# A change to a kernel

A Trainium2 kernel in Tile. Each change is traced through the code before it is run; then its result is given, and at the end why.

## The inputs

From the reference program:

~~~python
D_MODEL = 2048
BATCH = 1
SEQ = 256
DEPTH = 2
N_MEM = 256
NUM_MIXERS = 2
N_A = (DEPTH + 1) // 2
N_B = DEPTH // 2
MIX_WIDTH = (3 * D_MODEL) // 4
XA_HEADS = 4
XA_WIDTH = D_MODEL - MIX_WIDTH
XA_DIM = XA_WIDTH // XA_HEADS
HGRN_HEAD_DIM = 128
HGRN_HEADS = MIX_WIDTH // HGRN_HEAD_DIM
GLA_HEADS = 4
GLA_KEY_WIDTH = MIX_WIDTH // 2
GLA_DK = GLA_KEY_WIDTH // GLA_HEADS
GLA_DV = MIX_WIDTH // GLA_HEADS
GLA_GATE_RANK = 16
GLA_GATE_NORMALIZER = 16.0
CHUNK = 64
D_FF = ((8 * D_MODEL // 3 + 255) // 256) * 256
EPS = 1e-6
HGRN_IN = 4 * MIX_WIDTH + XA_WIDTH
GLA_IN = 2 * GLA_KEY_WIDTH + 2 * MIX_WIDTH + GLA_GATE_RANK + XA_WIDTH
kernel_name = "hgrn2_gla_interleaved_memxattn_trunk"
_drawn_inputs = setup_inputs
def setup_inputs(seed: int = 0) -> dict:
    key = jax.random.key(seed)
    ks = jax.random.split(key, 20)
    f32 = jnp.float32
    def nrm(k, shape, scale):
        return jax.random.normal(k, shape, f32) * scale
    def gain(k, shape):
        return 1.0 + 0.02 * jax.random.normal(k, shape, f32)
    return {
        "x": jax.random.normal(ks[0], (BATCH, SEQ, D_MODEL), f32),
        "mem": jax.random.normal(ks[1], (BATCH, N_MEM, D_MODEL), f32),
        "norm_mix": gain(ks[2], (DEPTH, D_MODEL)),
        "norm_ffn": gain(ks[3], (DEPTH, D_MODEL)),
        "norm_mem": gain(ks[4], (D_MODEL,)),
        "norm_final": gain(ks[5], (D_MODEL,)),
        "hgrn_w_in": nrm(ks[6], (N_A, D_MODEL, HGRN_IN), D_MODEL ** -0.5),
        "hgrn_lb_logits": nrm(ks[7], (N_A, MIX_WIDTH), 0.5),
        "hgrn_onorm": gain(ks[8], (N_A, HGRN_HEAD_DIM)),
        "gla_w_in": nrm(ks[9], (N_B, D_MODEL, GLA_IN), D_MODEL ** -0.5),
        "gla_w_gk": nrm(ks[10], (N_B, GLA_GATE_RANK, GLA_KEY_WIDTH), GLA_GATE_RANK ** -0.5),
        "gla_b_gk": nrm(ks[11], (N_B, GLA_KEY_WIDTH), 0.01),
        "gla_onorm": gain(ks[12], (N_B, GLA_DV)),
        "w_mem_kv": nrm(ks[13], (DEPTH, D_MODEL, 2 * XA_WIDTH), D_MODEL ** -0.5),
        "w_out": nrm(ks[14], (DEPTH, D_MODEL, D_MODEL), D_MODEL ** -0.5),
        "w_gate_up": nrm(ks[15], (DEPTH, D_MODEL, 2 * D_FF), D_MODEL ** -0.5),
        "w_down": nrm(ks[16], (DEPTH, D_FF, D_MODEL), D_FF ** -0.5),
    }
def setup_inputs(seed=0):
    import zlib
    import numpy as np
    out = dict(_drawn_inputs(seed))
    spreads = {}
    factors = {'norm_ffn': 2.727,
     'norm_mem': 8.0,
     'norm_final': 7.528,
     'hgrn_onorm': 4.132,
     'gla_b_gk': 25.355,
     'gla_onorm': 40.937}
    for name, (base, spread) in spreads.items():
        noise = np.random.default_rng([zlib.crc32(name.encode()), seed]).standard_normal(out[name].shape)
        drawn = base * np.exp(spread * noise) if base else spread * noise
        out[name] = __import__('jax').numpy.asarray(drawn.astype(out[name].dtype))
    for name, factor in factors.items():
        out[name] = (out[name] * factor).astype(out[name].dtype)
    return out
~~~

## The kernel

This version passes the check below. Parts that the changes do not touch are left out, as marked.

~~~python
from contextlib import ExitStack
import numpy as np
import concourse.bass as bass
import concourse.tile as tile
from concourse import mybir
from concourse._compat import with_exitstack
F32 = mybir.dt.float32
F32R = mybir.dt.float32r
BF16 = mybir.dt.bfloat16
U8 = mybir.dt.uint8
AF = mybir.ActivationFunctionType
ALU = mybir.AluOpType
AX = mybir.AxisListType
P = 128
T = 256
NT = T // P
D = 2048
KT = D // P
NQ = KT // 4
MIX = 1536
XA = 512
XH = 4
DFF = 5632
GR = 16
DK = 192
DV = 384
# ... lines 27 to 31 left out
def trunk_kernel(ctx: ExitStack, tc: tile.TileContext, x, mem, norm_mix, norm_ffn, norm_mem,
# ... lines 33 to 35 left out
    const = ctx.enter_context(tc.tile_pool(name="const", bufs=1))
    wts = ctx.enter_context(tc.tile_pool(name="wts", bufs=1))
    away = ctx.enter_context(tc.tile_pool(name="away", bufs=1, space=bass.MemoryType.DRAM))
    opp = ctx.enter_context(tc.tile_pool(name="opp", bufs=8))
    work = ctx.enter_context(tc.tile_pool(name="work", bufs=1))
    small = ctx.enter_context(tc.tile_pool(name="small", bufs=4))
    psum = ctx.enter_context(tc.tile_pool(name="psum", bufs=8, space=bass.MemoryType.PSUM))
# ... lines 43 to 49 left out
    for q, tg in enumerate(("F", "K", "Q", "sc")):
        mtok.append(work.tile([P, NT, 512], F32, tag=tg, name=f"mtok{q}"))
# ... lines 52 to 54 left out
    mrow = work.tile([P, P], F32, tag="T", name="mrow")
    nc.gpsimd.memset(mrow, 0.0)
    nc.sync.dma_start(out=mrow[0:KT, :], in_=norm_mem.rearrange("(k p) -> k p", p=P))
    prow = work.tile([P, P], F32, tag="scx", name="prow")
# ... lines 59 to 84 left out
    def load_params():
# ... lines 86 to 97 left out
        maskf = work.tile([P, NT, len(LEVELS) + 1, 64], F32, tag="Q", name="maskf")
# ... lines 99 to 130 left out
    pe, ve, ac = Engine(nc.tensor), Engine(nc.vector), Engine(nc.scalar)
    def here():
        return [(e, e.last) for e in (ve, ac)]
# ... lines 134 to 137 left out
    waiting = []
    def due(key, work):
        waiting.append((key, len(waiting), work))
        waiting.sort(key=lambda w: w[0])
# ... lines 142 to 150 left out
    def square_sum(src, acc, name):
        junk = work.tile([P, 512], BF16, tag="junk", name=f"junk_{name}")
        ac.activation(out=junk[:, 0:src.shape[1]], in_=src, func=AF.Square, accum_out=acc)
    class Quad:
# ... lines 155 to 159 left out
        def put(self, k, n, ps, gain=None):
            ho = self.h[:, k:k + n, :].rearrange("p k t -> p (k t)")
            lo = self.l[:, k:k + n, :].rearrange("p k t -> p (k t)")
            if gain is None:
                ac.activation(out=ho, in_=ps, func=AF.Copy)
                ve.tensor_tensor(out=lo, in0=ps, in1=ho.bitcast(F32), op=ALU.subtract)
            else:
                ac.activation(out=ho, in_=ps, func=AF.Copy, scale=gain)
# ... lines 168 to 177 left out
    def turns(ps, srcs, by=None):
# ... lines 179 to 181 left out
    def make_quad(quad, src, gains, same=False, parts=range(2), back=False):
# ... lines 183 to 191 left out
    def later(*pieces):
        pending.extend(pieces)
# ... lines 194 to 203 left out
    def side(shape, name):
        return wts.tile(shape, F32, tag="parts", name=name, bufs=6)
    def new_raw():
        i = n_w[0]
        n_w[0] += 1
        return i, wts.tile([P, 4, 512], F32, tag="raw", name=f"raw{i}", bufs=3)
    def split(src, name, by=2, turned=False, between=None):
        if isinstance(src, list):
            both = wts.tile([P, 2, 2, 512], F32R, tag="parts", name=f"parts{name}", bufs=6)
            for k in (1, 0):
                hi = both[:, 0, k:k + 1, :]
                ac.activation(out=hi, in_=src[k], func=AF.Copy, scale=-1.0)
# ... lines 216 to 221 left out
        if n == 1:
            both = wts.tile([P, 2, 1, 512], F32R, tag="part", name=f"parts{name}", bufs=2)
        else:
            both = wts.tile([P, 2, 2, 512], F32R, tag="parts", name=f"parts{name}", bufs=6)
        for k in range(0, n, by):
            j = min(k + by, n)
            if turned:
                hi = both[:, 0, k:j, 0:m]
                ac.activation(out=hi, in_=src[:, k:j, :], func=AF.Copy, scale=-1.0)
# ... lines 231 to 233 left out
            ac.copy(out=both[:, 0, k:j, 0:m], in_=src[:, k:j, :])
            low = (nc.gpsimd if free_port else ve).tensor_tensor(
                out=both[:, 1, k:j, 0:m], in0=src[:, k:j, :], in1=both[:, 0, k:j, 0:m].bitcast(F32), op=ALU.subtract)
            if free_port:
                tc.add_manual_dep(low.ins, free_port.pop(0), mybir.DependencyInfo(
# ... lines 239 to 241 left out
        i, raw = new_raw()
# ... lines 243 to 247 left out
    def project(quads, order, w, c0, n, name, parts=None, prep=None, by_tile=None, onto=None, key=None):
        parts = parts or [(0, n)]
        ps = [[mm_ps(f"{name}_{i}_{t}") for t in range(NT)] for i in range(len(parts))]
        if by_tile is None:
            groups = [([qi], range(NT)) for qi in range(len(order))]
        else:
            groups = [(range(len(order)), [t]) for t in range(NT)]
        got = {}
        for qis, ts in groups:
            for qi in qis:
                q = order[qi]
                if prep:
                    prep(q)
                if qi not in got:
                    got[qi] = weights(w, 4 * q, 4, c0, n)
                    if key is not None:
                        mark(key + qi)
                if onto and qi == 0:
                    for t in ts:
                        ac.copy(out=ps[0][t], in_=onto(t))
                for k, (hi, lo) in enumerate(got[qi]):
                    if key is None and (k == 2 or (k == 0 and qi > 0)):
                        step()
                    first = qi == 0 and k == 0 and not onto
                    last = qi == len(order) - 1 and k == 3
                    for t in ts:
                        xh, xl = quads[q].x(k, t)
                        for i, (o, m) in enumerate(parts):
                            acc = ps[i][t][:, 0:m]
                            free = dict(skip_group_check=True) if onto else {}
                            pe.matmul(acc, xh, hi[:, o:o + m], start=first, stop=False, **free)
                            pe.matmul(acc, xh, lo[:, o:o + m], start=False, stop=False, **free)
                            pe.matmul(acc, xl, hi[:, o:o + m], start=False, stop=last, **free)
            if by_tile is not None:
                by_tile(ts[0], ps[0][ts[0]])
        return ps if len(parts) > 1 else ps[0]
    PAIRS = "SSSSSOSB"
    HOMES = (("hq", "hq"),) * 4 + (("F", "K"), ("T", "sc"), ("Q", None), ("v", "gate"))
    FACTORS = {"S": ("x10", "x00", "x01", "x11", "s", "d0", "u", "z"), "O": ("x10", "x00", "x01", "x11", "d0", "d1"),
               "B": ("x10", "x00", "x01", "x11", "s", "d0", "u", "z", "d1")}
    class Forms:
        def __init__(self, p, name):
# ... lines 290 to 293 left out
            if tl is None:
                both = work.tile([P, 2, n, P], F32R, tag=th, name=f"{name}hl")
                self.h, self.l = both[:, 0], both[:, 1]
            else:
                pool = opp if th == "hq" else work
# ... lines 299 to 304 left out
        def put(self, ps, gains):
            g = work.tile([P, 8, P], F32, tag="stg", name=f"{self.name}g", bufs=2)
            for k in range(2):
                ac.activation(out=g[:, 2 * k:2 * k + 2, :], in_=ps[:, 2 * k * P:(2 * k + 2) * P].rearrange(
                    "p (a t) -> p a t", t=P), func=AF.Copy, scale=gains[k])
            tt = ve.tensor_tensor
            def parts(i, j, n):
                ac.copy(out=self.h[:, i:i + n, :], in_=g[:, j:j + n, :])
# ... lines 313 to 328 left out
    def load_apart(w, p, c1):
        both = work.tile([P, 1, 512], F32, tag="scx", name=f"T{n_w[0]}_{p}")
# ... lines 331 to 334 left out
    def load_pair(raw, w, p, c0, c1, n, kind, fed):
# ... lines 336 to 341 left out
        if kind == "S" and fed:
            rows = column(w, p, c1, n)
            if fed is True:
# ... lines 345 to 347 left out
        if kind == "S" and fed:
# ... lines 349 to 351 left out
    def seven(i, raw, fed, between=None, b00=None, ahead=None):
        n = raw.shape[2]
        tt = ve.tensor_tensor
        apart = fed if fed and fed is not True else None
# ... lines 356 to 362 left out
        if not fed:
            tt(out=raw[:, 1, :], in0=raw[:, 1, :], in1=raw[:, 2, :], op=ALU.add)
        if fed and begun:
# ... lines 366 to 369 left out
        if not (fed and begun):
# ... lines 371 to 386 left out
    class Pair:
        MORE = ("s", "d0", "u", "z")
        def __init__(self, name, more):
            self.main = opp.tile([P, 2, 4, P], F32R, tag="hq", name=f"{name}x")
# ... lines 391 to 399 left out
        def put(self, ps, gains):
            v = ps.rearrange("p (a t) -> p a t", t=P)
            if self.more is None:
                for k in range(2):
                    a = slice(2 * k, 2 * k + 2)
                    ac.activation(out=self.main[:, 0, a, :], in_=v[:, a, :], func=AF.Copy, scale=gains[k])
# ... lines 406 to 408 left out
            g = work.tile([P, 8, P], F32, tag="stg", name=f"{self.name}g", bufs=2)
            for k in range(2):
                a = slice(2 * k, 2 * k + 2)
                ac.activation(out=g[:, a, :], in_=v[:, a, :], func=AF.Copy, scale=gains[k])
            further(g)
            for part, j in ((self.main, 0), (self.more, 4)):
                ac.copy(out=part[:, 0], in_=g[:, j:j + 4, :])
                ve.tensor_tensor(out=part[:, 1], in0=g[:, j:j + 4, :], in1=part[:, 0].bitcast(F32), op=ALU.subtract)
    class Pairs:
        def __init__(self, a, b):
            self.pairs = a, b
        def x(self, k, t):
            return self.pairs[k // 2].x(k % 2, t)
    class More:
        def __init__(self, quad, j, tag, name):
            self.x = lambda k, t: quad.x(2 * j + k, t)
            a = slice(2 * j, 2 * j + 2)
            g = work.tile([P, 8, P], F32, tag="stg", name=f"{name}g", bufs=2)
# ... lines 427 to 429 left out
            self.more = (opp if tag == "hq" else work).tile([P, 2, 4, P], F32R, tag=tag, name=f"{name}m")
            ac.copy(out=self.more[:, 0], in_=g[:, 4:8, :])
# ... lines 432 to 440 left out
    def project_two(pairs, plan, w, c0, c1, n, name, give, view=lambda ps: ps, onto=None, prep=None, behind=None,
                    base=0, fed=True):
# ... lines 443 to 461 left out
        def early():
            l, r = give()
            out.extend((l(0), l(1), r(0), r(1)))
            s0, s1, e1, e0 = out
            ac.copy(out=s0, in_=view(ps[1][:, 0:n]))
# ... lines 467 to 475 left out
        def come(at):
            i, raw = new_raw()
            if i == 0:
                load_pair(raw, w, order[at], c0, c1, n, plan[at], fed)
            if prep:
                prep(at)
            if i > 0:
                load_pair(raw, w, order[at], c0, c1, n, plan[at], fed)
            return i, raw
        def ahead(at):
            i, raw = come(at)
            came.append((i, raw, split(raw[:, 0:1, 0:n], f"{i}a")[0]))
        for at, (p, kind) in enumerate(zip(order, plan)):
            i, raw, b00 = came.pop() if came else (*come(at), None)
            if kind == "S":
                more = (lambda: ahead(at + 1)) if plan[at + 1:at + 2] == "S" else None
                args = seven, i, raw[:, :, 0:n], fed, None, b00, more
                todo = held(behind, *args) if behind else args[0](*args[1:])
                last = at == plan.rindex("S")
                for b in (1, 6, 7, 5, 2, 4, 3) if last else (3, 2, 1, 6, 7, 5, 4):
                    product(b, pairs[p].get(todo[b][0]), todo[b][1])
# ... lines 497 to 505 left out
            for k, (lf, rt) in enumerate(((b00, b01), (b10, b11))):
                step()
                for b, t, right_factor in ((2, 0, lf), (4, 1, lf), (8, 1, rt), (3, 0, rt)):
                    if b == 8 and len(pending) > MANY:
                        step()
                    product(b, pairs[p].x(k, t), right_factor)
        for to, b in zip(out, (2, 4, 3, 8)):
            add(to, b, to)
    def project_halves(forms, kinds, order, w, c0, c1, name, key, keep, apart):
# ... lines 515 to 533 left out
        def ahead(at):
            if at < len(order) and kinds[order[at]] == "S":
                i, raw = come(at)
                came.append((i, raw, split(raw[:, 0:1, :], f"{i}a")))
        for at, p in enumerate(order):
# ... lines 539 to 547 left out
            else:
# ... lines 549 to 552 left out
                if kind == "O":
                    todo.append([(2, "x01", b10), (5, "x11", b11), (4, "x11", b10), (3, "d1", b11)])
                else:
# ... lines 556 to 558 left out
                    todo.append([(2, "x01", b10), (3, "x01", b11), (7, "x11", b11), (4, "x11", e1)])
# ... lines 560 to 566 left out
    def h_quad(hq, q, gain, ss, name, queue=later, sevens=SEVEN):
        for t in range(NT):
            square_sum(h[:, t, q * 512:(q + 1) * 512], ss[:, t, q:q + 1], f"{name}{q}{t}")
        def turn():
            both = []
            for p in (2 * q, 2 * q + 1):
                both.append(Pair(f"{name}{p}", p < sevens))
                ps = transposes([lambda t, c=(2 * p + k) * P: h[:, t, c:c + P] for k in range(2)], f"tp_{name}{p}", True)
                both[-1].put(ps, [gain[:, 2 * p + k:2 * p + k + 1] for k in range(2)])
            hq[q] = Pairs(*both)
            hq.setdefault("pairs", {}).update({2 * q: both[0], 2 * q + 1: both[1]})
# ... lines 578 to 596 left out
    def new_ss(name):
        return small.tile([P, NT, NQ], F32, tag="hss", name=name)
# ... lines 599 to 603 left out
    def more_of(quads, p, tag, name, behind=None):
        pairs = quads["pairs"]
        pairs[p] = held(behind, More, quads[p // 2], p % 2, tag, name) if behind else More(quads[p // 2], p % 2, tag, name)
    def quad_pairs(quads):
        quads["pairs"] = {p: Half(quads, p) for p in range(len(PAIRS))}
    memq = {}
    quad_pairs(memq)
    def prep_mem(at):
        if at == 2:
            begun.extend(here())
# ... lines 614 to 616 left out
        if q not in seen:
# ... lines 618 to 628 left out
            for p in (2 * q, 2 * q + 1):
                if f"{p}S" in MEM[0]:
                    later(None, lambda p=p: more_of(memq, p, "hq", f"mem{p}"))
# ... lines 632 to 634 left out
    def mem_scale():
        mss = small.tile([P, NT, 4], F32, tag="mss", name="mss", bufs=1)
        for q in range(NQ):
            for t in range(NT):
                if q == 0:
                    ac.hold = dict(begun)[ac]
                square_sum(mtok[q][:, t, :], mss[:, t, q:q + 1], f"m{q}{t}")
        mred = small.tile([P, NT], F32, tag="mred", name="mred", bufs=1)
# ... lines 643 to 645 left out
    for l in range(2):
        kv = side([P, 2, XH * T], f"kv{l}")
        kT.append(kv[:, 0, :].rearrange("p (h t) -> p h t", t=T))
        vm.append(kv[:, 1, :].rearrange("p (m c) -> p m c", c=XA))
        ks = work.tile([P, NT, XA], F32, tag="stg", name=f"ks{l}", bufs=2)
        project_two(memq["pairs"], MEM[l], w_mem_kv[l], 0, XA, XA, f"m{l}",
                    lambda: [lambda t: ks[:, t, :], lambda t: vm[l][:, t, :]], prep=prep_mem if l == 0 else None)
        if l == 0:
            later(*[lambda p=p: more_of(memq, p, "hq", f"mem{p}") for p in range(len(PAIRS))
# ... lines 655 to 657 left out
            hq, ss, first_turns = {}, new_ss("ss_x"), []
            for q in range(NQ):
                h_quad(hq, q, g_mix[0], ss, "hx", later if q > 1 else first_turns.append)
        for d in (ks, vm[l]):
            for t in range(NT):
                ac.activation(out=d[:, t, :], in_=d[:, t, :], func=AF.Copy, scale=rm[:, t:t + 1])
# ... lines 664 to 670 left out
    def attention(l, ps, r, yq):
        xs = work.tile([P, NT, XA], F32, tag="stg", name=f"xs{l}", bufs=2)
        for t in range(NT):
            for c0, src in ps[t]:
                ac.activation(out=xs[:, t, c0:c0 + src.shape[1]], in_=src, func=AF.Copy, scale=r[:, t:t + 1])
        scale = float(P) ** -0.5
        st = {}
        def turn_queries():
            st["xT"] = xT = work.tile([P, XH, T], F32, tag="Q", name=f"xT{l}")
# ... lines 680 to 682 left out
        def softmax(t):
            xT = st["xT"]
            prob = st["prob", t] = work.tile([P, XH, T], F32, tag="FK"[t], name=f"prob{l}{t}")
            mx, nb, sm, rs = [small.tile([P, XH], F32, tag=tg, bufs=2, name=f"{tg}{l}{t}") for tg in ("mx", "nb", "sm", "rs")]
            for j in range(2):
# ... lines 688 to 693 left out
                ve.tensor_scalar(out=nb[:, 2 * j:2 * j + 2], in0=mx[:, 2 * j:2 * j + 2],
                                        scalar1=-scale, scalar2=None, op0=ALU.mult)
                for i in range(2):
                    c = 2 * j + i
                    ac.activation(out=prob[:, c, :], in_=sp[:, i * T:(i + 1) * T], func=AF.Exp,
                                         scale=scale, bias=nb[:, c:c + 1], accum_out=sm[:, c:c + 1])
# ... lines 700 to 703 left out
        def turn_probs(m):
            pT = st["pT", m] = work.tile([P, XH, T], F32, tag=("T", "sc")[m], name=f"pT{l}{m}")
# ... lines 706 to 709 left out
        def mix():
            quad = yq[3] = Quad("tq", f"y{l}_3")
# ... lines 712 to 721 left out
    def decays(st, F, name):
        n = F.shape[2]
        tots = work.tile([P, n * T], F32, tag="T", name=f"T{name}")
        st["T"] = {1: F.rearrange("p t n c -> p (t n c)")}
        at = 0
# ... lines 727 to 732 left out
    def put_queries(st, Q, banks, scale):
        n, ns = 2, Q.shape[3]
        tq, tp, c = ns * P, n * P, (2, n * P // 2)
        for j, ps in enumerate(banks):
            ac.activation(out=at(Q, j * n * P, (tq + 1, NT), c), in_=at(ps, 0, (tp + 1, NT), c), func=AF.Copy, scale=scale)
        for j, ps in enumerate(banks):
            ve.scalar_tensor_tensor(out=at(Q, j * n * P + 1, (tq - 1, NT), c), in0=at(ps, 1, (tp - 1, NT), c), scalar=scale,
                                    in1=at(st["T"][2], j * n * P // 2, (tq // 2, NT), (1, n * P // 2)),
                                    op0=ALU.mult, op1=ALU.mult)
        for j, ps in enumerate(banks):
            ac.activation(out=at(Q, (ns * NT + j * n) * P + 2, (tq - 2, NT), (4, n * P // 4), (1, 2)),
                          in_=at(ps, 1, (tp - 1, NT), (4, n * P // 4), (2, 2)), func=AF.Copy, scale=scale)
    def pack(st, m, home):
        n = st["K"].shape[2]
        nb = n * P // (2 * m)
        ac.copy(out=at(home, 0, (m, NT), (2 * m, nb), (1, m)), in_=at(st["K"], 0, (n * P + m, NT), (2 * m, nb), (1, m)))
        st["keys"] = home
    def first_keys(st, name):
        pack(st, 1, work.tile([P, st["K"].shape[2], P], F32, tag="scx", name=f"k1{name}"))
    def gated_scores(st, heads, name):
# ... lines 753 to 779 left out
        def even_diagonal():
            sc = st["sc"] = work.tile([P, ng, P], F32, tag="sc", name=f"sc{name}")
# ... lines 782 to 786 left out
        def pairs():
# ... lines 788 to 805 left out
        def across():
            scx = st["scx"] = work.tile([P, nh, P], F32, tag="scx", name=f"scx{name}")
# ... lines 808 to 811 left out
            ac.copy(out=scx.rearrange("p a t -> p (a t)"), in_=px[:, 0:nh * P])
        return [even_diagonal, None, pairs, None, lambda: level(2), lambda: level(3), None, lambda: level(4),
# ... lines 814 to 821 left out
    def hgrn_group(w, g, hq, r, yq):
        st = {}
        def stages(plan, *what):
            dst = []
            def give():
                for c0, name, func in what:
                    tag, bufs = ("stg", 2) if name in "fq" else (name, 1)
                    dst.append(work.tile([P, NT, 512], F32, tag=tag, name=f"{name}s{g}", bufs=bufs))
                return [lambda t, d=d: d[:, t, :] for d in dst]
            (ca, na, fa), (cb, nb, fb) = what
            project_two(hq["pairs"], plan, w, ca + 512 * g, cb + 512 * g, 512, f"h{na}{g}", give)
            for d, (c0, name, func) in zip(dst, what):
                for t in range(NT):
                    ac.activation(out=d[:, t, :], in_=d[:, t, :], func=func, scale=r[:, t:t + 1])
            return dst
        def turn_f():
            F = work.tile([P, NT, 4, P], F32, tag="F", name=f"F{g}")
            K = st["K"] = work.tile([P, NT, 4, P], F32, tag="K", name=f"K{g}")
# ... lines 840 to 849 left out
        def turn_q():
            Q = st["Q"] = work.tile([P, 2, NT, 4, P], F32, tag="Q", name=f"Q{g}")
            put_queries(st, Q, [by_tiles([lambda t, c=2 * j + i: qs[:, t, c * P:(c + 1) * P] for i in range(2)], f"tq{g}{j}")
                                for j in range(2)], 1.0)
        def read():
            for t in range(NT):
# ... lines 856 to 862 left out
                for a in range(4):
                    c = slice(a * P, (a + 1) * P)
                    ve.scalar_tensor_tensor(out=gate[:, t, c], in0=po[:, c], scalar=ro[:, a:a + 1],
                                                   in1=gate[:, t, c], op0=ALU.mult, op1=ALU.mult)
        def turn_y():
            yq[g] = make_quad(Quad("tq", f"y0_{g}"), lambda k, t: gate[:, t, k * P:(k + 1) * P], lambda k: g_ho, same=True, back=True)
        fs, qs = stages("----SSS-", (MIX, "f", AF.Sigmoid), (0, "q", AF.Silu))
        later(None, None, turn_f, turn_q, None, None, *gated_scores(st, [[0], [1], [2], [3]], f"h{g}"))
        v, gate = stages("----SSS-" if g < 2 else "----SS--", (2 * MIX, "v", AF.Copy), (3 * MIX, "gate", AF.Silu))
        later(*([None, None, read, None, turn_y] if g < 2 else [read, None, turn_y]))
    def hgrn(hq, scale, yq):
        w = hgrn_w_in[0]
        later(*first_turns)
        got = []
        ps = project(hq, (2, 3, 0, 1), w, 4 * MIX, XA, "hx", prep=lambda q: q == 1 and got.append(scale()))
        r, = got
        attention(0, [[(0, ps[t])] for t in range(NT)], r, yq)
        for g in range(3):
            hgrn_group(w, g, hq, r, yq)
    def gla_pair(w, pr, dec, decay, hq, r, yq):
        kw = MIX // 2
        st = {}
        def turn_k():
            decays(st, dec[pr], f"g{pr}")
            K = st["K"] = work.tile([P, NT, 4, P], F32, tag="K", name=f"GK{pr}")
            for j in range(2):
                tp = by_tiles([lambda t, i=i: ks[:, t, j, i * P:(i + 1) * P] for i in range(2)], f"tgk{pr}{j}")
                ac.copy(out=K[:, :, 2 * j:2 * j + 2, :].rearrange("p t h c -> p t (h c)"), in_=tp.rearrange("p (t c) -> p t c", t=NT))
            first_keys(st, f"g{pr}")
        def turn_q():
            Q = st["Q"] = work.tile([P, 2, NT, 4, P], F32, tag="Q", name=f"GQ{pr}")
            put_queries(st, Q, [by_tiles([lambda t, i=i: qs[:, t, j, i * P:(i + 1) * P] for i in range(2)], f"tgq{pr}{j}")
                                for j in range(2)], float(DK) ** -0.5)
        def read(a):
            hd = 2 * pr + a
            for t in range(NT):
                po = aux_ps(f"gpo{hd}{t}")
                readout(st, a, 2, t, lambda s: v[a][:, s, :], po[:, 0:DV])
                ss = small.tile([P, 4], F32, tag="oss", name=f"goss{hd}{t}")
                square_sum(po[:, 0:DV], ss[:, 0:1], f"go{hd}{t}")
                ro = rstd(ss[:, 0:1], 1, DV, f"gro{hd}{t}")
                ve.scalar_tensor_tensor(out=gate[a][:, t, :], in0=po[:, 0:DV], scalar=ro[:, 0:1],
                                               in1=gate[a][:, t, :], op0=ALU.mult, op1=ALU.mult)
        def turn_y(a):
            hd = 2 * pr + a
            for i in range(3):
                f = 3 * hd + i
                q, k = divmod(f, 4)
                if k == 0:
                    yq[q] = Quad("tq", f"y1_{q}")
                tp = transposes([lambda t: gate[a][:, t, i * P:(i + 1) * P]], f"ty1_{f}", True)
                yq[q].put(k, 1, tp[:, 0:T], g_go[:, i:i + 1])
        dst = []
        def give():
            for name in "kq":
                dst.append(work.tile([P, NT, 2, T], F32, tag="stg", name=f"gs{name}{pr}", bufs=2))
                nc.gpsimd.memset(dst[-1][:, :, :, DK:T], 0.0)
            return [lambda t, d=d: d[:, t, :, 0:DK] for d in dst]
        project_two(hq["pairs"], "-----SS-", w, kw + pr * 2 * DK, pr * 2 * DK, 2 * DK, f"gk{pr}", give,
                    lambda ps: ps.rearrange("p (a c) -> p a c", c=DK), fed=False)
        for d in dst:
            for t in range(NT):
                ac.activation(out=d[:, t, :, 0:DK], in_=d[:, t, :, 0:DK], func=AF.Copy, scale=r[:, t:t + 1])
        ks, qs = dst
        scores = gated_scores(st, [[0, 1], [2, 3]], f"g{pr}")
        if pr == 0:
            scores[5:5] = [lambda: decay(1), None]
        later(None, None, turn_k, turn_q, None, None, *scores)
        GLA = (("-----SS-", "-----SS-"), ("-----SS-", "-----SS-"))
        gate, v = [], []
        for a in range(2):
            def give():
                for dst, tag in ((gate, "gate"), (v, "v")):
                    dst.append(work.tile([P, NT, DV], F32, tag=tag, name=f"g{tag}{pr}{a}"))
                return [lambda t, d=d[a]: d[:, t, :] for d in (gate, v)]
            project_two(hq["pairs"], GLA[pr][a], w, 2 * kw + MIX + (2 * pr + a) * DV, 2 * kw + (2 * pr + a) * DV, DV,
                        f"gg{pr}{a}", give, fed=False)
            for dst, func in ((gate[a], AF.Silu), (v[a], AF.Copy)):
                for t in range(NT):
                    ac.activation(out=dst[:, t, :], in_=dst[:, t, :], func=func, scale=r[:, t:t + 1])
            later(None, None, lambda a=a: read(a), None, lambda a=a: turn_y(a))
    def gla(hq, scale, yq):
        w = gla_w_in[0]
        half = (GR + XA) // 2
        kv = side([P, 2, XH * T], "kv")
        nc.scalar.dma_start(out=kv, in_=kv_out)
        kT[1] = kv[:, 0, :].rearrange("p (h t) -> p h t", t=T)
        vm[1] = kv[:, 1, :].rearrange("p (m c) -> p m c", c=XA)
        gk = side([P, 6, T], "gk")
        wgk = gk[:, 0:4, :]
# ... lines 953 to 965 stand in the diff
            tp = transposes([lambda t: low[:, t, :]], "tlow")
            ve.tensor_copy(lowT, tp[:, 0:T])
        def decay(pr):
            F = dec[pr] = work.tile([P, NT, 4, P], F32, tag="F", name=f"GF{pr}")
            ab = work.tile([P, NT, 4, P], F32, tag="stg", name=f"ab{pr}", bufs=2)
            for a in range(2):
                hd = 2 * pr + a
                zp = aux_ps(f"zp{hd}")
                for j in range(2):
                    pe.matmul(zp[:, j * T:(j + 1) * T], wgk[:, hd, j * P:(j + 1) * P], lowT,
                                     start=True, stop=True)
                for j in range(2):
                    zs = zp[:, j * T:(j + 1) * T].rearrange("p (t c) -> p t c", c=P)
                    bz = b_gk[j][:, hd:hd + 1]
                    ac.activation(out=ab[:, :, 2 * a + j, :], in_=zs, func=AF.Abs, bias=bz)
                    ve.tensor_scalar(out=F[:, :, 2 * a + j, :], in0=zs, scalar1=bz, scalar2=0.0,
                                            op0=ALU.add, op1=ALU.min)
            abf = ab.rearrange("p t n c -> p (t n c)")
            Ff = F.rearrange("p t n c -> p (t n c)")
            ac.activation(out=abf, in_=abf, func=AF.Exp, scale=-1.0)
# ... lines 986 to 992 stand in the diff
    PARTS = ((0,), (1, 2), (3, 4), (5, 6), (7, 8), (9, 10))
    KINDS = ("SHHSHOSO", "HHSSSOSO", "SSHSSOSO", "SSSSSOSS", "SSSSSOSS")
    ORDERS = ((0, 1, 2, 3, 4, 5, 6, 7), (0, 1, 2, 5, 3, 4, 6, 7))
    WHEN = (dict(sums=101, gate=101, turn=((102, 103), (104, 105)), back=(13, 101)),
            dict(sums=10, gate=12, turn=((12, 100), (12, 100)), back=(100, 101)),
            dict(sums=10, gate=12, turn=((12, 101), (12, 101)), back=(100, 101)),
            dict(sums=10, gate=11, turn=((13, 101), (13, 101)), back=(13, 101)))
    def ffn(l, forms, r, after, tail=None):
        sq = {}
        ready = {}
        def first(b):
            if KINDS[min(b, 4)][0] != "S":
                return {}
            return ready.pop(b, None) or {0: load_apart(w_gate_up[l], 0, DFF + 512 * b)}
        def up_block(b):
            ps = project_halves(forms, KINDS[min(b, 4)], ORDERS[b > 0], w_gate_up[l], 512 * b, DFF + 512 * b, f"f{l}_{b}_",
                                100 * b, 0 if b else 3, first(b))
            when = WHEN[min(b, 3)]
            got = {}
            def sums():
                got["e"] = e = work.tile([P, NT, 512], F32, tag="stg", name=f"e{l}_{b}", bufs=2)
                got["s"] = s = work.tile([P, NT, 512], F32, tag="stg", name=f"s{l}_{b}", bufs=2)
                e0, e1, s0, s1 = e[:, 0, :], e[:, 1, :], s[:, 0, :], s[:, 1, :]
                ac.copy(out=e0, in_=ps[1])
                for out, p, q in ((e1, 6, e0), (s0, 2, e0), (s1, 7, e1), (e0, 5, s1), (e1, 5, e1),
                                  (s1, 4, s1), (e1, 3, e1)):
                    ve.tensor_tensor(out=out, in0=ps[p], in1=q, op=ALU.add)
                    if (p == 6 or out is e0) and b:
                        free_port.append(ve.last)
            def gate():
                e, s = got["e"], got["s"]
                for t in range(NT):
                    ac.activation(out=s[:, t, :], in_=s[:, t, :], func=AF.Silu, scale=r[:, t:t + 1])
                for t in range(NT):
                    ve.scalar_tensor_tensor(out=s[:, t, :], in0=e[:, 1 - t, :], scalar=r[:, t:t + 1], in1=s[:, t, :],
                                            op0=ALU.mult, op1=ALU.mult)
            def turn(j):
                if j == 0:
                    sq[b] = Quad("tq", f"s{l}_{b}")
                got[j] = transposes([lambda t, c=(2 * j + i) * P: got["s"][:, t, c:c + P] for i in range(2)],
                                    f"tp_{sq[b].h.name}{j}")
            due(100 * b + when["sums"], sums)
            due(100 * b + when["gate"], gate)
            for j, (k0, k1) in enumerate(when["turn"]):
                due(100 * b + k0, lambda j=j: turn(j))
                due(100 * b + k1, lambda j=j: sq[b].put(2 * j, 2, got[j]))
        def down(i, n, key, back):
            if i == len(PARTS) - 1:
                if n == NQ - 1 and tail:
                    flush()
                    project(sq, PARTS[i], w_down[l], 512 * n, 512, f"fd{l}_{i}_{n}", by_tile=tail,
                            onto=lambda t: h[:, t, D - 512:D])
                    return
                ps = project(sq, PARTS[i], w_down[l], 512 * n, 512, f"fd{l}_{i}_{n}")
                add_h(ps, 512 * n, 512)
                after(n)
                return
            hs = h[:, :, 512 * n:512 * n + 512]
            ps = project(sq, PARTS[i], w_down[l], 512 * n, 512, f"fd{l}_{i}_{n}", onto=lambda t: hs[:, t, :], key=key)
            def give_back():
                for t in range(NT):
                    ac.copy(out=hs[:, t, :], in_=ps[t])
            due(back, give_back)
        todo = []
        for b in range(DFF // 512):
            up_block(b)
            if b + 1 < DFF // 512:
                ready[b + 1] = first(b + 1)
            todo += [(i, n) for i, part in enumerate(PARTS) if part[-1] == b - 1 for n in range(NQ)]
            for j in range(2):
                if todo:
                    down(*todo.pop(0), 100 * b + 10 + 2 * j, 100 * b + WHEN[min(b, 3)]["back"][j])
        mark(100 * (DFF // 512 + 1))
        Engine.kept = False
        last = PARTS[-1]
        sq["pairs"] = {p: Half(sq, p) for p in range(2 * last[0], 2 * last[-1] + 2)}
        n = 0
        made = []
        for plan in ENDS[l]:
            for p, tag in ((2 * last[0] + int(c), "FKT"[int(c)] if c < "3" else "sc") for c in plan[::2] if c + "S" in plan):
                if p not in made:
                    made.append(p)
                    more_of(sq, p, tag, f"s{l}_{p}")
            parts = []
            def give():
                parts.extend(work.tile([P, NT, 512], F32, tag="stg", name=f"fd{l}_{n + i}s", bufs=2) for i in range(2))
                return [lambda t, d=d: d[:, t, :] for d in parts]
            project_two(sq["pairs"], plan, w_down[l], 512 * n, 512 * n + 512, 512, f"fd{l}_{n}", give, base=2 * last[0],
# ... lines 1081 to 1084 left out
        for n in range(n, NQ):
# ... lines 1086 to 1089 left out
    scale = lambda ss=ss: h_scale(ss, "rx", True)
    for l in range(2):
        yq = {}
        (hgrn if l == 0 else gla)(hq, scale, yq)
        hq2, ss2 = {}, new_ss(f"ss_f{l}")
        quad_pairs(yq)
        mores = [lambda p=p, tag=tag: more_of(yq, p, tag, f"y{l}_{p}", turned[0])
# ... lines 1097 to 1101 left out
        def one(n, order):
            ps = project(yq, order, w_out[l], 512 * n, 512, f"wo{l}_{n}", prep=lambda q: n == 0 and q == 2 and y_done())
# ... lines 1104 to 1107 left out
        parts = []
        def give():
            parts.extend(work.tile([P, NT, 512], F32, tag="stg", name=f"wo{l}_{n}s", bufs=2) for n in range(2))
            return [lambda t, d=d: d[:, t, :] for d in parts]
        project_two(yq["pairs"], OUT, w_out[l], 512, 1024, 512, f"wo{l}", give,
# ... lines 1113 to 1115 left out
        one(3, range(NQ))
# ... lines 1117 to 1119 left out
        if l == 0:
            hq = {}
            ffn(0, hq2, r2, lambda n: h_quad(hq, n, g_mix[1], ss, "hm1_", sevens=2))
            scale = lambda ss=ss: h_scale(ss, "rm1", True)
        else:
            gf = []
            def close(n, t):
                hs = h[:, t, n * 512:(n + 1) * 512]
                square_sum(hs, ss[:, t, n:n + 1], f"fin{n}{t}")
                if n < NQ - 1:
                    ve.tensor_tensor(out=hs, in0=hs, in1=gf[-1][:, n % 2 * 512:(n % 2 + 1) * 512], op=ALU.mult)
            def last(n):
                if n % 2 == 0:
                    gf.append(work.tile([P, 1024], F32, tag="stg", name=f"gf{n}", bufs=2))
# ... lines 1134 to 1137 left out
            def tail(t, ps):
                red = small.tile([P, NT], F32, tag="hred", name=f"fin_red{t}")
                ve.reduce_sum(out=red[:, 0:1], in_=ss[:, t, 0:NQ - 1], axis=AX.X)
                ve.tensor_scalar(out=red[:, 1:2], in0=red[:, 0:1], scalar1=1.0 / D, scalar2=EPS, op0=ALU.mult, op1=ALU.add)
                square_sum(ps, ss[:, t, NQ - 1:NQ], f"fin{NQ - 1}{t}")
                v = small.tile([P, 8], F32, tag="rv", name=f"rfin{t}_v")
                r = small.tile([P, 8], F32, tag="rr", name=f"rfin{t}_r")
                ve.tensor_scalar(out=v[:, 0:1], in0=ss[:, t, NQ - 1:NQ], scalar1=1.0 / D, scalar2=red[:, 1:2],
                                 op0=ALU.mult, op1=ALU.add)
                nc.gpsimd.tensor_tensor(out=r[:, 0:1], in0=v[:, 0:1], in1=mhalf[:, 0:1], op=ALU.pow)
                for c0, c1 in ((0, 512), (1024, 1536), (512, 1024), (1536, D)):
                    hs = h[:, t, c0:c1]
                    if c0 == 1024:
                        ac.activation(out=hs, in_=hs, func=AF.Copy, scale=r[:, 0:1])
# ... lines 1152 to 1172 left out
def kernel(**inputs):
# ... lines 1174 to 1178 left out
    for name, a in {**given, **_constants()}.items():
        arrays[f"in_{name}_dram"] = a
        args.append(nc.dram_tensor(f"in_{name}_dram", a.shape, mybir.dt.from_np(a.dtype), kind="ExternalInput").ap())
    for i, (shape, dtype) in enumerate(_OUTS):
        dt = mybir.dt.from_np(np.dtype(dtype))
        args.append(nc.dram_tensor(f"out_{i}_dram", shape, dt, kind="ExternalOutput").ap())
# ... lines 1185 to 1188 left out
~~~

## The check

Each version is built for the chip and then run in the instruction-level simulator with its race detector on. The run must end, and the outputs must be finite and agree with the reference within bounds. A version can fail by a data race, a semaphore race, a deadlock, NaN or inf, wrong values, a read of memory that it has not written, or a refusal by the build. The simulator fills memory that was never written with NaN and refuses most reads of bytes that still belong to an earlier tile. Tile gives a tile its slot at its first write; tiles of one tag take their slots in the order in which the code first writes them, while other ready work may be reordered; a deadlock over slots is found when the kernel is built. The race detector takes semaphore waits and drains, with what follows from them, as order. Queue order serves between TensorE's matmuls and transposes, except in the row-tile case below; on another engine it does not order a compute instruction's write after an earlier compute instruction's read, whatever the distance. It also counts as data races, when nothing orders them, two engines on one PSUM bank and 32-partition quadrant, reads included; two matmuls from different row tiles of one tiling mode into one bank and quadrant; and two Pool instructions in which different Q7 cores both read or both write the same 16 partitions, the cores being counted from each operand's start partition. A wait on an engine's compute instruction covers its earlier compute instructions. Most reads of SBUF or PSUM bytes last written under another tensor's name are refused, padding included.

## Change 1, to the kernel above

~~~diff
--- before.py
+++ after.py
@@ -953,13 +953,17 @@
         nc.gpsimd.memset(wgk, 0.0)
         nc.sync.dma_start(out=wgk[0:GR, :, 0:DK], in_=gla_w_gk[0].rearrange("r (h c) -> r h c", c=DK))
         got = []
-        psx = [project(hq, range(NQ), w, 3 * MIX + i * half, half, f"gx{i}",
-                       prep=lambda q: len(got) == 0 and q == 3 and got.append(scale())) for i in range(2)]
+        psx = []
+        def give():
+            psx.extend(work.tile([P, NT, half], F32, tag="stg", name=f"gx{i}s", bufs=2) for i in range(2))
+            return [lambda t, d=d: d[:, t, :] for d in psx]
+        project_two(hq["pairs"], "-----SS-", w, 3 * MIX, 3 * MIX + half, half, "gx", give,
+                    prep=lambda at: at == 4 and got.append(scale()), fed=False)
         r, = got
         low = gk[:, 4, :].rearrange("p (t c) -> p t c", c=P)
         nc.gpsimd.memset(low, 0.0)
         for t in range(NT):
-            ac.activation(out=low[:, t, 0:GR], in_=psx[0][t][:, 0:GR], func=AF.Copy, scale=r[:, t:t + 1])
+            ac.activation(out=low[:, t, 0:GR], in_=psx[0][:, t, 0:GR], func=AF.Copy, scale=r[:, t:t + 1])
         lowT = gk[:, 5, :]
         dec = {}
         def turn_low():
@@ -986,7 +990,7 @@
             ac.activation(out=abf, in_=abf, func=AF.Ln, bias=1.0)
             ve.tensor_tensor(out=Ff, in0=Ff, in1=abf, op=ALU.subtract)
             ac.activation(out=Ff, in_=Ff, func=AF.Exp, scale=1.0 / 16.0)
-        attention(1, [[(0, psx[0][t][:, GR:half]), (half - GR, psx[1][t][:, 0:half])] for t in range(NT)], r, yq)
+        attention(1, [[(0, psx[0][:, t, GR:half]), (half - GR, psx[1][:, t, :])] for t in range(NT)], r, yq)
         later(turn_low, lambda: decay(0))
         for pr in range(2):
             gla_pair(w, pr, dec, decay, hq, r, yq)
~~~

### Trace

1. The hunks.
 - Hunk 1a: the two `project` calls (PSUM results `psx[i][t]`) become one `project_two` over columns `3 * MIX` and `3 * MIX + half`. `psx` becomes two SBUF tiles `[P, NT, half]`, tag `stg`, bufs=2. The scale prep moves to `at == 4`.
 - Hunk 1b: the `low` activation reads `psx[0][:, t, 0:GR]` from SBUF.
 - Hunk 2: `attention` receives slices of the two SBUF tiles in place of PSUM slices.

2. Shapes. half = (16 + 512) / 2 = 264 and 3 * MIX = 4608. The column ranges are 4608..4872 and 4872..5136. GLA_IN = 1536 + 3072 + 16 + 512 = 5136, so the last column lies exactly at the end. In attention, piece 0 is `psx[0][:, t, 16:264]`, 248 wide at c0 = 0. Piece 1 is 264 wide at c0 = 248. Together they fill 512 = XA. Indices are right.

3. Are 264 columns legal in `project_two`? A bank holds 512 fp32, and 264 fit. The raw tile `[P, 4, 512]` is sliced `raw[:, :, 0:n]`. The plan "-----SS-" with `fed=False` is the one that `gla_pair` uses with n = 384. `view` defaults to identity, and `give` returns two callables l, r indexed by t, as `early` needs: `out.extend((l(0), l(1), r(0), r(1)))`. No fault here.

4. Is `got` filled exactly once? `come(at)` calls `prep(at)` once per position: the main loop pops `came` if `ahead` made it, else calls `come`. Position 4 is "-", so it is reached once and `r, = got` unpacks one value. Within `project_two`, r is not needed. What `scale` reads is `ss`, whose square sums are issued at once in `h_quad`, before `turn` is queued. That closes for the printed part.

5. Are the pairs available? `h_quad` registers `hq["pairs"]` inside `turn`, which may still be pending for the last quads. The default order of `project_two` is left out, so this stays open. The seven-product pairs are those with `p < sevens` = 2, made early. Their `g` in `Pair.put` is a `stg` tile, written and read before `psx` if their turn has run by then.

6. Slots of tag `stg`. Every printed user says bufs=2: the tag has two slots in `work`. The first writes in `gla`, in code order, are:
 - `psx[0]` (gx0s), first written in `early` by `ac.copy(out=s0, ...)`: one slot.
 - `psx[1]` (gx1s), also written inside `project_two`: the other slot.
 - `xs1` in `attention(1, ...)`: `xs = work.tile([P, NT, XA], F32, tag="stg", name=f"xs{l}", bufs=2)`: a third tile.
Which of the first two frees a slot for `xs1`?

7. Readers of `psx[0]` after `project_two`: the `low` activations for t = 0 and 1, then in `attention` `ac.activation(out=xs[:, t, c0:c0 + src.shape[1]], in_=src, ...)` with piece 0, for t = 0 and t = 1. Readers of `psx[1]` after `project_two`: the same activation with piece 1, t = 0 and t = 1. A tile's release depends on all its accessors.

8. Hand run of the four activations:
 - t = 0, piece 0: writes xs[:, 0, 0:248], reads psx[0][:, 0, 16:264]. It is the first write of `xs1`, so it needs a `stg` slot.
 - t = 0, piece 1: writes xs[:, 0, 248:512], reads psx[1][:, 0, :].
 - t = 1, piece 0: last reader of `psx[0]`.
 - t = 1, piece 1: last reader of `psx[1]`.
The slot of `psx[0]` comes free only after the third instruction and that of `psx[1]` only after the fourth. Both write `xs1`, which has no address until the first has a slot. The first itself reads `psx[0]`. So the first write of `xs1` waits for a release that waits for instructions behind that same write.

9. Could some order escape this? Reordering the four does not help: each writes `xs1`, and each of the two held tiles has readers among them. Before the change the sources were PSUM tiles of the `psum` pool, so `xs1` competed with no live `stg` operand. `gla_pair` also holds two `stg` tiles, but scales them in place (`out=d[...]`, `in_=d[...]`), needing no third tile there. The change has no such in-place path; `xs` is a separate tile.

10. Remaining places. `low` is read from SBUF by ScalarE with a pointer scale, which is legal. `kv`, `gk` and `wgk` are untouched. `ab` in `decay` is a later `stg` tile and lies behind the same blockage.

11. Weighing. The slot cycle among `psx[0]`, `psx[1]` and `xs1` holds on every schedule and is found when slots are allotted, before any simulation. The hidden order of pairs in step 5 is only a possible fault. The forecast is a deadlock reported by the build at the first activation of `attention(1, ...)`.

Verdict before the run: it deadlocks (chance of passing: 3 in 100).

### Result

The version deadlocked.

~~~text
DeadlockException: Deadlock detected!
Tile xs1_10296 (needed by I-10297, InstActivation from kernel.py::122) is waiting for a slot of tag 'stg' of pool 'work' (bufs=2); all of that tag's slots are held by gx0s_10258, gx1s_10259.
Tile parts226a_10435 (needed by I-10436, InstTensorCopy from kernel.py::122) is waiting for a slot of tag 'parts' of pool 'wts' (bufs=6); all of that tag's slots are held by gk_9966, kv_9964, parts224a_10304, parts224b_10307, parts225a_10354, parts225b_10357.
Tile raw229_10597 (needed by I-10598, InstDMACopy from kernel.py::347) is waiting for a slot of tag 'raw' of pool 'wts' (bufs=3); all of that tag's slots are held by raw226_10432, raw227_10478, raw228_10540.
If the tiles on a line above must be live at the same time, raise bufs= for their tag or give some of them another tag.
  line 1189, in kernel: with tile.TileContext(nc) as tc:
~~~

## Trying a fix

Steps 6 to 8 found it: xs1_10296 waits for one of the two `stg` slots, held by gx0s_10258 and gx1s_10259, whose last readers write `xs1`. The `parts` and `raw` lines likely follow. The tags `gate` and `v`, next written in `gla_pair`, can hold the projections instead.

~~~diff
--- before.py
+++ after.py
@@ -956,5 +956,5 @@
         psx = []
         def give():
-            psx.extend(work.tile([P, NT, half], F32, tag="stg", name=f"gx{i}s", bufs=2) for i in range(2))
+            psx.extend(work.tile([P, NT, half], F32, tag=tg, name=f"gx{i}s") for i, tg in enumerate(("gate", "v")))
             return [lambda t, d=d: d[:, t, :] for d in psx]
         project_two(hq["pairs"], "-----SS-", w, 3 * MIX, 3 * MIX + half, half, "gx", give,
~~~

With both projections outside `stg`, `xs1` competes with no operand of its own. Each new tile takes 2112 bytes per partition, within the 4096 of `[P, NT, 512]` already used under `gate` and `v`, and is last read before `gla_pair` writes those tags. The feed-forward forms there should be finished. The remaining risk is a hidden user of either tag, or pending work in the left-out lines that leaves `xs1` unread when `gla_pair` needs both `stg` slots. Chance of passing: 85 in 100.

The patched version passed the check.

The run confirms that the build allots every slot and the whole check passes; it was not run on a chip. The patch cures the fault and keeps the whole change. It gives up the independence of `gate` and `v`: their first writes in `gla_pair` now wait for the copies into `xs`. Moving `xs` to another tag is another place to mend. That the feed-forward forms had finished with both tags was a guess at left-out lines.

## Why change 1 failed

The rule that decides the case is Tile's: a tile gives up its slot only after all its accessors, and the number of slots is fixed by `bufs`, as the code and the message both show. The repair removes the cycle itself rather than silencing a report.

On a chip. The build stops while the instructions are being ordered, so no program exists and nothing reaches a chip.

The trace in hindsight. The forecast before the run of change 1 was right. Steps 6 to 8 decided it, and the sums of step 2 hold when recounted.

Step 9 holds for `gla_pair`: the scaling is in place and needs no third tile. `turn_k` and `turn_q` read `ks` and `qs` later, and `scores[5:5] = [lambda: decay(1), None]` makes `ab` of tag `stg` only after them in the queue. That makes no cycle, because `ab` is not computed from `ks` or `qs` and their reads in `turn_k` and `turn_q` stand before it.

Steps 3 to 5 rested partly on left-out lines. The patched version keeps the same call, plan and prep and passed, which settles the doubt about pair readiness in step 5. No second fault appeared behind the first. Step 10 words one access wrongly: ScalarE reads `psx[0]` from SBUF there and writes `low`.

To carry over. When a change puts a helper's operands under a tag, count them together with the tiles of that tag that the helper first writes before its last read of them, against the slots of the tag.
